# A change to a kernel

A Trainium2 kernel in raw Bass. Each change is traced through the code before it is run; then its result is given, and at the end why.

## The inputs

From the reference program:

~~~python
D_MODEL = 1024
BATCH = 1
SEQ = 1024
DEPTH = 1
CTX_LEN = 256
GRID_W = 64
D_MIX = D_MODEL
HEAD_DIM = 64
D_ATTN = D_MIX // 2
N_Q_HEADS = D_ATTN // HEAD_DIM
N_KV_HEADS = 2
Q_PER_KV = N_Q_HEADS // N_KV_HEADS
D_KV = N_KV_HEADS * HEAD_DIM
D_LRU = D_MIX - D_ATTN
LRU_BLOCKS = 8
LRU_BLOCK = D_LRU // LRU_BLOCKS
CONV_W = 4
CONV_PAD_LEFT = 2
RG_C = 8.0
ROPE_THETA = 10000.0
ROPE_FREQS = HEAD_DIM // 4
Q_BLOCK = 128
D_IN = D_ATTN + 2 * D_KV + 2 * D_LRU
PEER_HEADS = 8
PEER_NKEYS = 128
PEER_N = PEER_NKEYS * PEER_NKEYS
PEER_DKEY = 256
PEER_TOPK = 16
PEER_CHUNK = 128
N_MOD = 6
EPS = 1e-6
kernel_name = "hybrid_rglru_gqa_peer_prefix_dit"
_drawn_inputs = setup_inputs
def setup_inputs(seed: int = 0) -> dict:
    key = jax.random.key(seed)
    ks = jax.random.split(key, 26)
    f32 = jnp.float32
    def nrm(k, shape, scale):
        return jax.random.normal(k, shape, f32) * scale
    def gain(k, n):
        return 1.0 + 0.02 * jax.random.normal(k, (DEPTH, n), f32)
    a0 = jax.random.uniform(ks[25], (DEPTH, 2, D_LRU), f32, 0.9, 0.999)
    rg_lambda = jnp.log(a0) - jnp.log1p(-a0)
    return {
        "x": nrm(ks[0], (BATCH, SEQ, D_MODEL), 1.0),
        "c": nrm(ks[1], (BATCH, D_MODEL), 1.0),
        "ctx": nrm(ks[2], (BATCH, CTX_LEN, D_MODEL), 1.0),
        "c_ctx": nrm(ks[3], (D_MODEL,), 1.0),
        "w_mod": nrm(ks[4], (DEPTH, D_MODEL, N_MOD * D_MODEL), 0.5 * D_MODEL ** -0.5),
        "b_mod": nrm(ks[5], (DEPTH, N_MOD * D_MODEL), 0.01),
        "g_pre_mix": gain(ks[6], D_MODEL),
        "g_post_mix": gain(ks[7], D_MODEL),
        "g_pre_ffn": gain(ks[8], D_MODEL),
        "g_post_ffn": gain(ks[9], D_MODEL),
        "w_in": nrm(ks[10], (DEPTH, D_MODEL, D_IN), D_MODEL ** -0.5),
        "q_norm_g": gain(ks[11], HEAD_DIM),
        "k_norm_g": gain(ks[12], HEAD_DIM),
        "conv_w": nrm(ks[13], (DEPTH, CONV_W, D_LRU), CONV_W ** -0.5),
        "conv_b": nrm(ks[14], (DEPTH, D_LRU), 0.01),
        "rg_wa": nrm(ks[15], (DEPTH, 2, LRU_BLOCKS, LRU_BLOCK, LRU_BLOCK), LRU_BLOCK ** -0.5),
        "rg_ba": nrm(ks[16], (DEPTH, 2, D_LRU), 0.01),
        "rg_wi": nrm(ks[17], (DEPTH, 2, LRU_BLOCKS, LRU_BLOCK, LRU_BLOCK), LRU_BLOCK ** -0.5),
        "rg_bi": nrm(ks[18], (DEPTH, 2, D_LRU), 0.01),
        "rg_lambda": rg_lambda,
        "w_out": nrm(ks[19], (DEPTH, D_MIX, D_MODEL), D_MIX ** -0.5),
        "peer_wq": nrm(ks[20], (DEPTH, D_MODEL, PEER_HEADS * PEER_DKEY), D_MODEL ** -0.5),
        "peer_subkeys": nrm(ks[21], (DEPTH, PEER_HEADS, 2, PEER_NKEYS, PEER_DKEY // 2), (PEER_DKEY // 2) ** -0.5),
        "peer_u": nrm(ks[22], (DEPTH, PEER_N, D_MODEL), D_MODEL ** -0.5),
        "peer_v": nrm(ks[23], (DEPTH, PEER_N, D_MODEL), D_MODEL ** -0.5),
    }
def setup_inputs(seed=0):
    import zlib
    import numpy as np
    out = dict(_drawn_inputs(seed))
    spreads = {}
    factors = {'g_post_ffn': 8.0, 'q_norm_g': 8.0, 'k_norm_g': 8.0, 'rg_ba': 8.0, 'rg_bi': 6.926}
    for name, (base, spread) in spreads.items():
        noise = np.random.default_rng([zlib.crc32(name.encode()), seed]).standard_normal(out[name].shape)
        drawn = base * np.exp(spread * noise) if base else spread * noise
        out[name] = __import__('jax').numpy.asarray(drawn.astype(out[name].dtype))
    for name, factor in factors.items():
        out[name] = (out[name] * factor).astype(out[name].dtype)
    return out
~~~

## The kernel

This version passes the check below. Parts that the changes do not touch are left out, as marked.

~~~python
from contextlib import ExitStack
import numpy as np
import concourse.bass as bass
from concourse import mybir
ALU = mybir.AluOpType
ACT = mybir.ActivationFunctionType
AX = mybir.AxisListType.X
F32 = mybir.dt.float32
U32 = mybir.dt.uint32
P = 128
D = 1024
KT = D // P
SEQ, CTX = 1024, 256
GRID_W = 64
NX, NC_ = SEQ // P, CTX // P
NTOK = NX + NC_
HD = 64
NQ, NKV = 8, 2
D_ATTN = NQ * HD
D_KV = NKV * HD
D_LRU = 512
LF = D_LRU // P
D_IN = D_ATTN + 2 * D_KV + 2 * D_LRU
QKV = D_ATTN + 2 * D_KV
CONV_W, PADL = 4, 2
GAP = 3
XLW = PADL + CTX + GAP + SEQ + 1
LW = CTX + GAP + SEQ
RG_C = 8.0
KEYS = CTX + SEQ
PH, NK, DK = 8, 128, 128
TOPK = 16
SLOTS = PH * TOPK
RING = 8
DIAGS = 4
EPS = 1e-6
NEG = -3.0e38
GELU_C, GELU_K = 0.044715, 0.7978845608028654
ATT_T = 3 * NQ
FRONT = (("out", 0), ("out", 1), ("hxT", 0), ("q", 0), ("q", 1), ("qT", 0), ("s", 0))
LATER = (("q", 2, 2), ("q", 3, 10), ("qT", 1, 18), ("s", 1, 44))
PER_HEAD = 10
MIX_AT, XM_AT, HXT_AT, QT_AT, SIM_AT = 97, 101, 107, (120, SLOTS + 20), (124, SLOTS + 46)
TOP_AT = (SLOTS + 4, SLOTS + 49)
TOP_EVERY = 8
HEAD_START = 6
V_VEC = [j for j in range(SLOTS) if j % 2 == 1]
V_PE = [j for j in range(SLOTS) if j not in V_VEC]
RANK = {j: i for part in (V_VEC, V_PE) for i, j in enumerate(part)}
assert len(V_PE) % DIAGS == 0
PAIR_STEPS = 31
CHUNK_STEPS = 185
class Chain:
    def __init__(self, eng, sem):
        self.eng, self.sem, self.base, self.k = eng, sem, 0, 0
    def step(self, ins):
        self.k += 1
        return ins.then_inc(self.sem, 1)
    def sync(self):
        self.eng.wait_ge(self.sem, self.base + self.k)
    def link(self, ins):
        self.step(ins)
        self.sync()
    def link_alone(self, ins, passed):
        self.link(ins)
        self.eng.sem_inc(passed, 1)
    def enter(self, i, per):
        self.start = self.base + self.k
        self.per = per
        self.base, self.k = self.start + i * per, 0
    def leave(self, count):
        assert self.k == self.per, (self.k, self.per)
        self.base, self.k = self.start + count * self.per, 0
def layer(nc, t):
    with ExitStack() as ctx:
        def sb(name, shape, dt=F32):
            return ctx.enter_context(nc.sbuf_tensor(name, shape, dt))
        def sem(name):
            return ctx.enter_context(nc.semaphore(name))
# ... lines 80 to 98 left out
        ARENA = 25680
        arena = sb("arena", [P, ARENA])
        at = [0]
        def view(n, *dims):
            assert at[0] + n <= ARENA, at[0] + n
            a = arena[:, at[0]:at[0] + n]
            at[0] += n
            if dims:
                names = "abcd"[:len(dims)]
                a = a.rearrange("p (%s) -> p %s" % (" ".join(names), " ".join(names)),
                                **dict(zip(names, dims)))
            return a
# ... lines 111 to 119 left out
        XL = view(LF * XLW, LF, XLW)
        Z = view(LF * SEQ, LF, SEQ)
# ... lines 122 to 150 left out
        att = view(4 * P, 4, P)
        xm_new, xm_cur, hx_new, hx_cur = (view(D) for _ in range(4))
        mix = view(D)
        hxT = view(KT * P, KT, P)
        sc = view(8 * NK, 8, NK)
        diag = view(DIAGS * P, DIAGS, P)
        ff = hxT.rearrange("p t n -> p (t n)")
        act_, gx, wt, gate, top = (view(SLOTS) for _ in range(5))
        idxf = gx
        vacc = hx_cur
        cand = view(TOPK * TOPK)
        cnd2 = view(TOPK * TOPK)
# ... lines 163 to 170 left out
        posu = sb("posu", [P, PH, TOPK], U32)
        idx_new = sb("idx_new", [P, SLOTS], U32)
        idx_u = sb("idx_u", [P, SLOTS], U32)
        idx_v = sb("idx_v", [P, SLOTS], U32)
        psum = ctx.enter_context(nc.psum_tensor("psum", [P, 8 * 512], F32))
        def bank(b, n=1):
            return psum[:, 512 * b:512 * (b + n)]
        q_scr = nc.dram_tensor("q_scr", (NX, P, 4 * P), F32, kind="Internal").ap()
        l_scr = nc.dram_tensor("l_scr", (LF, P, SEQ), F32, kind="Internal").ap()
        S = {n: sem(n) for n in (
# ... lines 181 to 191 left out
            "xm_var", "xm_sd", "hx_ready", "hxT_ready", "hxT_even", "hxT_odd", "q_ready", "q_out",
            "qT_ready", "qT_even", "qT_odd", "s_ready", "s_even", "s_odd", "gate_in", "gate_exp", "top_passed", "idx_ready",
            "xm_moved", "idx_taken", "u_opened", "v_opened", "u_used", "v_used", "vv_used", "gelu_in", "gelu_tanh", "w_ready", "diag_ready",
            "ffn_ready", "ffn_sq", "ffn_var", "ffn_sd", "ffn_read", "out_ready", "out_stored")}
# ... lines 196 to 198 left out
        def _(sp):
# ... lines 200 to 203 left out
            def mod_block(n):
                if n >= 2:
                    sp.wait_ge(S["wm_used"], n - 1)
                sp.dma_start(wm[:, n % 2, :, :], wmv[:, :, 512 * n:512 * n + 512])\
                    .then_inc(S["wm_loaded%d" % (n % 2)], 16)
# ... lines 209 to 239 left out
            sp.wait_ge(S["lru_ready"], LF * NTOK // 2)
            sp.wait_ge(S["z_ready"], LF * NX // 2)
            sp.dma_start(wq, t["wq"].rearrange("(t p) n -> p t n", p=P)).then_inc(S["wq_loaded"], 16)
            for f in range(LF):
# ... lines 244 to 246 left out
            def load_front(n, first):
                if not first:
                    sp.wait_ge(S["scores_ready"], NQ * n)
                sp.dma_start(qc, q_scr[bass.ds(n, 1)].rearrange("o p (j c) -> (o p) j c", j=4))\
                    .then_inc(S["q_loaded"], 16)
                if not first:
                    sp.wait_ge(S["out_half"], 2 * n)
                sp.dma_start(wo, wov[:, :, 0:512]).then_inc(S["wo_loaded"], 16)
                sp.dma_start(lc, l_scr[:, :, bass.ds(n * P, P)].rearrange("f p c -> p f c"))\
                    .then_inc(S["l_loaded"], 16)
            def load_rest(n, first):
                if not first:
                    sp.wait_ge(S["xm_moved"], n)
                sp.dma_start(xm_new, t["xin"][bass.ds(n + NC_, 1)].rearrange("o p d -> (o p) d"))\
                    .then_inc(S["xc_loaded"], 16)
                sp.wait_ge(S["out_half"], 2 * n + 1)
                sp.dma_start(wo, wov[:, :, 512:D]).then_inc(S["wo_loaded"], 16)
            def store(c):
                sp.wait_ge(S["out_ready"], c + 1)
                sp.dma_start(t["out"][bass.ds(c, 1)].rearrange("o p d -> (o p) d"), ff)\
                    .then_inc(S["out_stored"], 16)
                sp.wait_ge(S["out_stored"], 16 * c + 16)
                sp.sem_inc(S["ff_free"], 1)
            sp.sem_inc(S["ff_free"], 1)
            sp.wait_ge(S["q_stored"], 16 * NX)
            sp.wait_ge(S["lru_stored"], 16 * LF)
            load_front(0, True)
            load_rest(0, True)
            load_front(1, False)
            with sp.Fori(1, NX - 1) as n:
                load_rest(n, False)
                load_front(n + 1, False)
                store(n - 1)
            load_rest(NX - 1, False)
            store(NX - 2)
            store(NX - 1)
            sp.wait_ge(S["out_stored"], 16 * NX)
            sp.wait_ge(S["q_stored"], 16 * NX)
            sp.wait_ge(S["lru_stored"], 16 * LF)
        @block.gpsimd
        def _(pool):
            ch = Chain(pool, S["pool_chain"])
            ch.link(nc.gpsimd.memset(ident[:, :], 0.0))
            ch.link(nc.gpsimd.affine_select(out=ident[:, :], in_=ident[:, :], compare_op=ALU.not_equal, fill=1.0,
                                            base=0, pattern=[[-1, P]], channel_multiplier=1))
            nc.gpsimd.memset(ones, 1.0).then_inc(S["consts_made"], 1)
            nc.gpsimd.iota(iota16[:, :], pattern=[[1, TOPK]], base=0, channel_multiplier=0,
                           allow_small_or_imprecise_dtypes=True).then_inc(S["consts_made"], 1)
            pool.wait_ge(S["modc_ready"], 1)
            pool.wait_ge(S["wm_used"], 12)
            nc.gpsimd.memset(XL, 0.0).then_inc(S["bd_zeroed"], 1)
            nc.gpsimd.memset(bd, 0.0).then_inc(S["bd_zeroed"], 1)
            pool.sem_inc(S["q_free"], 1)
            with pool.Fori(0, NX) as x:
                pool.wait_ge(S["q_staged"], x + 1)
                pool.sem_inc(S["q_opened"], 1)
                pool.dma_start(q_scr[bass.ds(x, 1)].rearrange("o p n -> (o p) n"), qst)\
                    .then_inc(S["q_stored"], 16)
                pool.wait_ge(S["q_stored"], 16 * x + 16)
                pool.sem_inc(S["q_free"], 1)
            pool.sem_inc(S["v_used"], len(V_PE))
            pool.sem_inc(S["vv_used"], len(V_VEC))
            def v_free(c, j):
                if j in V_VEC:
                    pool.wait_ge(S["vv_used"], c * len(V_VEC) + RANK[j] + 1)
                else:
                    pool.wait_ge(S["v_used"], c * len(V_PE) + RANK[j] + 1)
            pool.wait_ge(S["lru_stored"], 16 * LF)
            pool.wait_ge(S["q_stored"], 16 * NX)
            def gather(table, idx, j, r):
                pool.indirect_dma_start(ring[:, r, :], None, t[table],
                                        bass.IndirectOffsetOnAxis(idx[:, j:j + 1], 0)).then_inc(got[r], 16)
            with pool.Fori(0, NX) as c:
                pool.wait_ge(S["idx_ready"], c + 1)
                pool.sem_inc(S["u_opened"], 1)
                ch.enter(c, 2)
                ch.link(nc.gpsimd.tensor_copy(idx_u[:, :], idx_new[:, :]))
                pool.sem_inc(S["idx_taken"], 1)
                for j in range(SLOTS):
                    if j < RING:
                        v_free(c, SLOTS - RING + j)
                    else:
                        pool.wait_ge(S["u_used"], c * SLOTS + j - RING + 1)
                    pool.sem_inc(S["u_opened"], 1)
                    gather("u", idx_u, j, j % RING)
                v_free(c, V_PE[-1])
                pool.sem_inc(S["v_opened"], 1)
                v_free(c, V_VEC[-1])
                pool.sem_inc(S["v_opened"], 1)
                ch.link(nc.gpsimd.tensor_copy(idx_v[:, :], idx_u[:, :]))
                for j in range(SLOTS):
                    if j < RING:
                        pool.wait_ge(S["u_used"], c * SLOTS + SLOTS - RING + j + 1)
                    else:
                        v_free(c + 1, j - RING)
                    pool.sem_inc(S["v_opened"], 1)
                    gather("v", idx_v, j, j % RING)
            ch.leave(NX)
        def wait(eng, name, val):
            if isinstance(val, int) and val <= 0:
                return
            eng.wait_ge(S[name], val)
        @block.scalar
        def _(act):
            ch = Chain(act, S["act_chain"])
            A = nc.scalar.activation
# ... lines 353 to 415 left out
            def probs(n, h):
                a, b = 44 + h % 2, 46 + h % 2
                act.wait_ge(S["negmax_ready"], n * NQ + h + 1)
                wait(act, "pt_ready", n * ATT_T + 3 * h)
                A(pr, psum[:, 0:KEYS], ACT.Exp, scale=HD ** -0.5, bias=small[:, a:a + 1],
                  accum_out=small[:, b:b + 1]).then_inc(S["probs_ready"], 1)
            def att_step(n, h):
                for g in range(3):
                    k = 4 if g < 2 else 2
                    act.wait_ge(S["pt_ready"], n * ATT_T + 3 * h + g + 1)
                    A(pT[:, 4 * g:4 * g + k, :], bank(3 + (3 * h + g) % 2)[:, 0:k * P], ACT.Copy)\
                        .then_inc(S["pt_out"], 1)
                if h + 1 < NQ:
                    probs(n, h + 1)
                act.wait_ge(S["pv_ready"], n * NQ + h + 1)
                o = 64 * (h % 2)
                A(att[o:o + 64, h // 2, :], bank(5)[0:64, 128 * (h % 2):128 * (h % 2) + 128], ACT.Copy)\
                    .then_inc(S["att_ready"], 1)
            def post(n, step, i):
                if (step, i) == ("out", 1):
                    act.wait_ge(S["out_half"], 2 * n + 2)
                    wait(act, "idx_ready", n)
                    A(mix, psum[:, 0:D], ACT.Square, accum_out=small[:, 48:49]).then_inc(S["mix_sq"], 1)
                    act.wait_ge(S["mix_var"], n + 1)
                    A(small[:, 49:50], small[:, 49:50], ACT.Sqrt).then_inc(S["mix_sd"], 1)
                    act.wait_ge(S["xm_ready"], n + 1)
                    A(mix, xm_new, ACT.Square, accum_out=small[:, 48:49]).then_inc(S["xm_sq"], 1)
                    act.wait_ge(S["xm_var"], n + 1)
                    A(small[:, 49:50], small[:, 49:50], ACT.Sqrt).then_inc(S["xm_sd"], 1)
                elif step == "hxT":
                    act.wait_ge(S["hxT_ready"], n + 1)
                    wait(act, "ff_free", n)
                    A(hxT[:, 4:8, :], bank(4), ACT.Copy).then_inc(S["hxT_odd"], 1)
                elif step == "q":
                    act.wait_ge(S["q_ready"], 4 * n + i + 1)
                    A(q_tok[:, 512 * (i % 2):512 * (i % 2) + 512], bank(i % 2), ACT.Copy).then_inc(S["q_out"], 1)
                elif step == "qT":
                    act.wait_ge(S["qT_ready"], 2 * n + i + 1)
                    A(q_T[:, 4:8, :], bank(4), ACT.Copy).then_inc(S["qT_odd"], 1)
                elif step == "s":
                    act.wait_ge(S["s_ready"], 2 * n + i + 1)
                    wait(act, "sc_used", 2 * n + i)
                    A(sc[:, 4:8, :], bank(5), ACT.Copy).then_inc(S["s_odd"], 1)
            def diags(c, lo, hi):
                if lo == 0:
                    act.wait_ge(S["w_ready"], c + 1)
                for j in range(lo, min(hi, SLOTS)):
                    if j in V_PE:
                        k = RANK[j]
                        act.wait_ge(S["v_used"], (c + 1) * len(V_PE) + k + 1 - DIAGS)
                        A(diag[:, k % DIAGS, :], ident[:, :], ACT.Copy, scale=wt[:, j:j + 1])\
                            .then_inc(S["diag_ready"], 1)
            def gates(n):
                act.wait_ge(S["gate_in"], n + 1)
                A(gate, gate, ACT.Exp).then_inc(S["gate_exp"], 1)
            def finish(c):
                act.wait_ge(S["ffn_ready"], c + 1)
                act.wait_ge(S["ff_free"], c + 1)
                A(ff, vacc, ACT.Square, accum_out=small[:, 52:53]).then_inc(S["ffn_sq"], 1)
                act.wait_ge(S["ffn_var"], c + 1)
                A(small[:, 53:54], small[:, 53:54], ACT.Sqrt).then_inc(S["ffn_sd"], 1)
            def gelu(c):
                act.wait_ge(S["gelu_in"], c + 1)
                A(gx, gx, ACT.Tanh, scale=GELU_K).then_inc(S["gelu_tanh"], 1)
            probs(0, 0)
            for h in range(NQ):
                att_step(0, h)
            for step in FRONT + LATER:
                post(0, *step[:2])
            gates(0)
            with act.Fori(0, NX - 1) as c:
                probs(c + 1, 0)
                for h in range(NQ):
                    att_step(c + 1, h)
                for step in FRONT:
                    post(c + 1, *step)
                gelu(c)
                done = 0
                for step, i, slot in LATER:
                    ahead = V_PE[RANK[next(j for j in V_PE if j >= slot)] + DIAGS]
                    diags(c, done, ahead)
                    done = ahead
                    post(c + 1, step, i)
                diags(c, done, SLOTS)
                gates(c + 1)
                finish(c)
            gelu(NX - 1)
            diags(NX - 1, 0, SLOTS)
            finish(NX - 1)
        @block.vector
        def _(dve):
            ch = Chain(dve, S["vec_chain"])
            V = nc.vector
            dve.sem_inc(S["ffn_read"], 1)
            dve.wait_ge(S["tanh_c"], 1)
            dve.wait_ge(S["consts_made"], 2)
            ch.link(V.scalar_tensor_tensor(csil, csil, 1.0, ccol, ALU.add, ALU.mult))
            ch.link(V.tensor_scalar(csil, csil, 0.5, None, ALU.mult))
            ch.step(V.tensor_copy(sil2, csil.rearrange("p i t -> p t i")))
            ch.link(V.tensor_copy(silb, csil[:, 0, :].unsqueeze(2).broadcast_to([P, KT, P])))
            dve.sem_inc(S["silu_ready"], 1)
            def mod_row(n):
                dve.wait_ge(S["wm_used"], n + 1)
                src, at_ = bank(n % 2), slice(512 * (n % 2), 512 * (n % 2) + 512)
                if n < 4:
                    ins = V.tensor_copy(rowm[0:2, 512 * n:512 * n + 512], src[0:2, :])
                elif n < 6:
                    ins = V.tensor_tensor(G1[:, at_], src, G1[:, at_], ALU.mult)
                elif n < 8:
                    ins = V.tensor_copy(B2[:, at_], src)
                elif n < 10:
                    ins = V.scalar_tensor_tensor(A2[:, at_], src, 1.0, A2[:, at_], ALU.add, ALU.mult)
# ... lines 528 to 555 left out
            def pair(m, latent):
# ... lines 557 to 561 left out
                ch.link(V.reciprocal(small[:, 4:6], small[:, 2:4]))
                ch.step(V.tensor_scalar(xp[:, 0, :], xp[:, 0, :], small[:, 4:5], None, ALU.mult))
                V.tensor_scalar(xp[:, 1, :], xp[:, 1, :], small[:, 5:6], None, ALU.mult)\
                    .then_inc(S["xn_ready"], 1)
                sc_, sh_ = (0, 1) if latent else (2, 3)
# ... lines 567 to 596 left out
                            def half_of(ap, which, heads=k_):
                                ap = ap.rearrange("p (h x s f) -> p h x s f", x=2, s=2, f=16)
                                return ap[:, :, :, which, :]
# ... lines 600 to 630 left out
            lb = lrub[:, :, :, :].rearrange("p d g f -> p (d g f)")
            ch.step(V.tensor_scalar(lb, lb, 0.5, None, ALU.mult))
            dve.wait_ge(S["lam_exp"], 1)
            ch.link(V.tensor_scalar(lt[:, 2, :], lt[:, 1, :], 2.0, None, ALU.add))
            ch.link(V.reciprocal(lt[:, 2, :], lt[:, 2, :]))
            ch.link(V.tensor_tensor(lt[:, 1, :], lt[:, 1, :], lt[:, 2, :], ALU.mult))
            ch.link(V.tensor_tensor(lt[:, 2, :], lt[:, 1, :], lt[:, 1, :], ALU.mult))
            ch.link(V.tensor_scalar(lt[:, 3, :], lt[:, 2, :], 1.0 / 17, None, ALU.mult))
            for k in range(15, 1, -2):
                ch.link(V.scalar_tensor_tensor(lt[:, 3, :], lt[:, 3, :], 1.0 / k, lt[:, 2, :], ALU.add, ALU.mult))
            ch.link(V.scalar_tensor_tensor(lt[:, 3, :], lt[:, 3, :], 1.0, lt[:, 1, :], ALU.add, ALU.mult))
            ch.link(V.tensor_scalar(lt[:, 4, :], lamf, -1.0, 0.0, ALU.mult, ALU.max))
            ch.link(V.scalar_tensor_tensor(lt[:, 4, :], lt[:, 3, :], 2.0, lt[:, 4, :], ALU.mult, ALU.add))
            ch.link(V.tensor_scalar(lruk[:, :], lt[:, 4, :], -RG_C / 2, None, ALU.mult))
            dve.sem_inc(S["lruk_ready"], 1)
            lx = slice(CTX + GAP, LW)
# ... lines 647 to 688 left out
                dve.sem_inc(S["lru_out"], 1)
                dve.sem_inc(S["lru_used"], 1)
            def negmax(n, h):
                a = 44 + h % 2
                dve.wait_ge(S["scores_ready"], n * NQ + h + 1)
                ch.link(V.tensor_reduce(small[:, a:a + 1], psum[:, 0:KEYS], AX, ALU.max))
                V.tensor_scalar(small[:, a:a + 1], small[:, a:a + 1], -HD ** -0.5, None, ALU.mult)\
                    .then_inc(S["negmax_ready"], 1)
            def att_step(n, h):
                b = 46 + h % 2
                dve.wait_ge(S["probs_ready"], n * NQ + h + 1)
                ch.link(V.reciprocal(small[:, b:b + 1], small[:, b:b + 1]))
                V.tensor_scalar(pr, pr, small[:, b:b + 1], None, ALU.mult).then_inc(S["probs_normed"], 1)
                if h + 1 < NQ:
                    negmax(n, h + 1)
            def root(count, at_, sq, var, sd):
                dve.wait_ge(S[sq], count)
                V.tensor_scalar(small[:, at_ + 1:at_ + 2], small[:, at_:at_ + 1], 1.0 / D, EPS,
                                ALU.mult, ALU.add).then_inc(S[var], 1)
                dve.wait_ge(S[sd], count)
                ch.link(V.reciprocal(small[:, at_ + 2:at_ + 3], small[:, at_ + 1:at_ + 2]))
            def top16(vals, idx, src, scratch):
                passed = S["top_passed"]
                ch.link_alone(V.max(vals[:, 0:8], src), passed)
                ch.step(V.max_index(idx[:, 0:8], vals[:, 0:8], src))
                ch.link_alone(V.match_replace(scratch, vals[:, 0:8], src, NEG), passed)
                ch.link_alone(V.max(vals[:, 8:16], scratch), passed)
                ch.link_alone(V.max_index(idx[:, 8:16], vals[:, 8:16], scratch), passed)
            def retrieve(n, u, fill, open_half):
                for j in range(4):
                    fill(TOP_AT[u] + TOP_EVERY * j)
                    dve.sem_inc(S["top_passed"], 1)
                    h = 4 * u + j
                    for p_ in range(2):
                        top16(tv[:, p_, :], ixu[:, h, p_, :], sc[:, 2 * j + p_, :], tk)
                    ch.link(V.tensor_tensor(cand.rearrange("p (a b) -> p a b", a=TOPK),
                                            tv[:, 0, :].unsqueeze(2).broadcast_to([P, TOPK, TOPK]),
                                            tv[:, 1, :].unsqueeze(1).broadcast_to([P, TOPK, TOPK]), ALU.add))
                    dve.sem_inc(S["top_passed"], 1)
                    top16(top[:, TOPK * h:TOPK * h + TOPK], posu[:, h, :], cand, cnd2)
                dve.sem_inc(S["sc_used"], 1)
                if u == 0:
                    open_half(1)
                fill(TOP_AT[u] + TOP_EVERY * 4)
                hs = slice(4 * u, 4 * u + 4)
                ch.step(V.tensor_scalar(pabu[:, 0], posu[:, hs, :], 4, None, ALU.logical_shift_right))
                ch.link(V.tensor_scalar(pabu[:, 1], posu[:, hs, :], 15, None, ALU.bitwise_and))
                for p_ in range(2):
                    ch.link(V.tensor_tensor(
                        oneh.rearrange("p h k a -> p (h k) a"),
                        pabu[:, p_].rearrange("p h k -> p (h k)").unsqueeze(2).broadcast_to([P, 4 * TOPK, TOPK]),
                        iota16[:, :].unsqueeze(1).broadcast_to([P, 4 * TOPK, TOPK]), ALU.is_equal))
                    ch.link(V.tensor_tensor(oneh, oneh, ixu[:, hs, p_, :].unsqueeze(2)
                                            .broadcast_to([P, 4, TOPK, TOPK]), ALU.mult))
                    ch.link(V.tensor_reduce(selv[:, p_], oneh, AX, ALU.add))
                if u == 0:
                    wait(dve, "idx_taken", n)
                ch.link(V.scalar_tensor_tensor(idxf[:, 64 * u:64 * u + 64],
                                               selv[:, 0].rearrange("p h k -> p (h k)"), float(NK),
                                               selv[:, 1].rearrange("p h k -> p (h k)"), ALU.mult, ALU.add))
                ch.link(V.tensor_copy(idx_new[:, 64 * u:64 * u + 64], idxf[:, 64 * u:64 * u + 64]))
            def post(n, fill):
                fill(MIX_AT)
                root(n + 1, 48, "mix_sq", "mix_var", "mix_sd")
                ch.link(V.scalar_tensor_tensor(mix, psum[:, 0:D], small[:, 50:51], G1, ALU.mult, ALU.mult))
                dve.wait_ge(S["xc_loaded"], 16 * n + 16)
                ch.link(V.tensor_tensor(xm_new, xm_new, mix, ALU.add))
                dve.sem_inc(S["xm_ready"], 1)
                fill(XM_AT)
                root(n + 1, 48, "xm_sq", "xm_var", "xm_sd")
                ch.link(V.scalar_tensor_tensor(hx_new, xm_new, small[:, 50:51], A2, ALU.mult, ALU.mult))
                ch.link(V.tensor_tensor(hx_new, hx_new, B2, ALU.add))
                dve.sem_inc(S["hx_ready"], 1)
                fill(HXT_AT)
                dve.wait_ge(S["hxT_ready"], n + 1)
                wait(dve, "ff_free", n)
                V.tensor_copy(hxT[:, 0:4, :], bank(3)).then_inc(S["hxT_even"], 1)
                def open_half(u):
                    fill(QT_AT[u])
                    dve.wait_ge(S["qT_ready"], 2 * n + u + 1)
                    V.tensor_copy(q_T[:, 0:4, :], bank(3)).then_inc(S["qT_even"], 1)
                open_half(0)
                for u in range(2):
                    fill(SIM_AT[u])
                    dve.wait_ge(S["s_ready"], 2 * n + u + 1)
                    ch.link(V.tensor_copy(sc[:, 0:4, :], bank(2)))
                    dve.sem_inc(S["s_even"], 1)
                    dve.wait_ge(S["s_odd"], 2 * n + u + 1)
                    dve.sem_inc(S["top_passed"], 1)
                    retrieve(n, u, fill, open_half)
                t3 = top.rearrange("p (h k) -> p h k", k=TOPK)
                g3 = gate.rearrange("p (h k) -> p h k", k=TOPK)
                V.tensor_tensor(g3, t3, t3[:, :, 0:1].broadcast_to([P, PH, TOPK]), ALU.subtract)\
                    .then_inc(S["gate_in"], 1)
                dve.sem_inc(S["idx_ready"], 1)
            def gates(n):
                g3 = gate.rearrange("p (h k) -> p h k", k=TOPK)
                dve.wait_ge(S["gate_exp"], n + 1)
                ch.link(V.tensor_reduce(small[:, 56:64], g3, AX, ALU.add))
                ch.link(V.reciprocal(small[:, 56:64], small[:, 56:64]))
                ch.link(V.tensor_tensor(g3, g3, small[:, 56:64].unsqueeze(2).broadcast_to([P, PH, TOPK]), ALU.mult))
            def move():
                ch.step(V.tensor_copy(xm_cur, xm_new))
                ch.link(V.tensor_copy(hx_cur, hx_new))
                dve.sem_inc(S["xm_moved"], 1)
            def u_slots(c, lo, hi, tokens):
                for j in range(lo, hi):
                    r = j % RING
                    dve.wait_ge(got[r], c * (16 * 2 * SLOTS // RING) + 16 * (j // RING + 1))
                    V.tensor_tensor_reduce(ring[:, r, :], ring[:, r, :], tokens, 1.0, 0.0, ALU.mult, ALU.add,
                                           act_[:, j:j + 1]).then_inc(S["u_used"], 1)
            def weights(c):
                dve.wait_ge(S["u_used"], c * SLOTS + SLOTS)
                ch.link(V.tensor_tensor(gx, act_, act_, ALU.mult))
                ch.link(V.tensor_scalar(gx, gx, GELU_C, 1.0, ALU.mult, ALU.add))
                V.tensor_tensor(gx, gx, act_, ALU.mult).then_inc(S["gelu_in"], 1)
                dve.wait_ge(S["v_used"], c * len(V_PE) + len(V_PE))
                ch.link(V.scalar_tensor_tensor(wt, act_, 0.5, gate, ALU.mult, ALU.mult))
                dve.wait_ge(S["gelu_tanh"], c + 1)
                ch.link(V.scalar_tensor_tensor(wt, gx, 1.0, wt, ALU.add, ALU.mult))
                dve.sem_inc(S["w_ready"], 1)
            def v_slots(c, lo, hi):
                for j in range(lo, hi):
                    if j not in V_VEC:
                        continue
                    r, k = j % RING, RANK[j]
                    if k:
                        dve.wait_ge(S["vv_used"], c * len(V_VEC) + len(V_VEC) + k)
                    dve.wait_ge(got[r], c * (16 * 2 * SLOTS // RING) + 16 * (SLOTS // RING + j // RING + 1))
                    if k == 0:
                        ins = V.tensor_scalar(vacc, ring[:, r, :], wt[:, j:j + 1], None, ALU.mult)
                    else:
                        ins = V.scalar_tensor_tensor(vacc, ring[:, r, :], wt[:, j:j + 1], vacc, ALU.mult, ALU.add)
                    ins.then_inc(S["vv_used"], 1)
            def finish(c):
                dve.wait_ge(S["vv_used"], (c + 2) * len(V_VEC))
                dve.wait_ge(S["v_used"], (c + 2) * len(V_PE))
                ch.link(V.tensor_tensor(vacc, bank(6, 2), vacc, ALU.add))
                dve.sem_inc(S["ffn_read"], 1)
                dve.sem_inc(S["ffn_ready"], 1)
                root(c + 1, 52, "ffn_sq", "ffn_var", "ffn_sd")
                ch.link(V.scalar_tensor_tensor(ff, vacc, small[:, 54:55], G2, ALU.mult, ALU.mult))
                ch.link(V.tensor_tensor(ff, ff, xm_cur, ALU.add))
                dve.sem_inc(S["out_ready"], 1)
            negmax(0, 0)
            for h in range(NQ):
                att_step(0, h)
            post(0, lambda upto: None)
            u_slots(0, 0, HEAD_START, hx_new)
            gates(0)
            move()
            with dve.Fori(0, NX - 1) as c:
                ch.enter(c, CHUNK_STEPS)
                done = [HEAD_START]
                def fill(upto):
                    lo, hi = done[0], min(upto, 2 * SLOTS)
                    if hi <= lo:
                        return
                    u_slots(c, lo, min(hi, SLOTS), hx_cur)
                    if lo < SLOTS <= hi:
                        weights(c)
                    v_slots(c, max(lo - SLOTS, 0), hi - SLOTS)
                    done[0] = hi
                negmax(c + 1, 0)
                for h in range(NQ):
                    fill(PER_HEAD * (h + 1))
                    att_step(c + 1, h)
                post(c + 1, fill)
                fill(2 * SLOTS)
                u_slots(c + 1, 0, HEAD_START, hx_new)
                gates(c + 1)
                finish(c)
                move()
            ch.leave(NX - 1)
            u_slots(NX - 1, HEAD_START, SLOTS, hx_cur)
            weights(NX - 1)
            v_slots(NX - 1, 0, SLOTS)
            finish(NX - 1)
        @block.tensor
        def _(pe):
            M = nc.tensor.matmul
            T = nc.tensor.transpose
            pe.wait_ge(S["consts_made"], 2)
            def mod_block(n):
                w = 2 if n < 4 else P
                wait(pe, "mod_out", n - 1)
                pe.wait_ge(S["wm_loaded%d" % (n % 2)], 16 * (n // 2 + 1))
                out = bank(n % 2)[0:w, :]
                M(out, lhsT=ones[0:1, 0:w], rhs=bmod[0:1, 512 * n:512 * n + 512], start=True, stop=False)
                for kt in range(KT):
                    lhs = sil2[:, kt, :] if n < 4 else silb[:, kt, :]
                    ins = M(out, lhsT=lhs, rhs=wm[:, n % 2, kt, :], start=False, stop=(kt == KT - 1))
                ins.then_inc(S["wm_used"], 1)
            pe.wait_ge(S["silu_ready"], 1)
            pe.wait_ge(S["bmod_loaded"], 16)
            for n in range(4):
                mod_block(n)
            pe.wait_ge(S["mod_out"], 4)
            for j in range(2 * KT):
                ins = T(bank(2)[:, 2 * j:2 * j + 2], rowm[0:2, j * P:(j + 1) * P], ident[0:2, 0:2])
            ins.then_inc(S["modT_ready"], 1)
            for n in range(4, 12):
                mod_block(n)
            pe.wait_ge(S["mod_out"], 12)
            pe.wait_ge(S["w_in_loaded"], 16)
            def pair(m, latent):
# ... lines 895 to 951 left out
            def scores(n, h):
                if h == 0:
                    pe.wait_ge(S["q_loaded"], 16 * n + 16)
                    wait(pe, "s_even", 2 * n)
                    wait(pe, "s_odd", 2 * n)
                wait(pe, "probs_ready", n * NQ + h)
                o = 64 * (h % 2)
                for b in range(0, KEYS, 512):
                    w = min(512, KEYS - b)
                    ins = M(psum[:, b:b + w], lhsT=qc[o:o + 64, h // 2, :], rhs=kT[o:o + 64, h // 4, b:b + w],
                            start=True, stop=True)
                ins.then_inc(S["scores_ready"], 1)
            def att_step(n, h):
                if h + 1 < NQ:
                    scores(n, h + 1)
                pe.wait_ge(S["probs_normed"], n * NQ + h + 1)
                for g in range(3):
                    l = 3 * h + g
                    wait(pe, "pt_out", n * ATT_T + l - 1)
                    for j in range(4 if g < 2 else 2):
                        kt = 4 * g + j
                        ins = T(bank(3 + l % 2)[:, j * P:(j + 1) * P], pr[:, kt * P:(kt + 1) * P], ident[:, :])
                    ins.then_inc(S["pt_ready"], 1)
                wait(pe, "att_ready", n * NQ + h - 1)
                for g in range(3):
                    l = 3 * h + g
                    pe.wait_ge(S["pt_out"], n * ATT_T + l + 1)
                    for kt in range(4 * g, 4 * g + (4 if g < 2 else 2)):
                        ins = M(bank(5)[0:64, 128 * (h % 2):128 * (h % 2) + 128],
                                lhsT=v[:, kt, 64 * (h // 4):64 * (h // 4) + 64], rhs=pT[:, kt, :],
                                start=(kt == 0), stop=(kt == NTOK - 1))
                ins.then_inc(S["pv_ready"], 1)
            def post(n, step, i):
                if step == "out":
                    if i == 0:
                        pe.wait_ge(S["att_ready"], n * NQ + NQ)
                        pe.wait_ge(S["l_loaded"], 16 * n + 16)
                    pe.wait_ge(S["wo_loaded"], 32 * n + 16 + 16 * i)
                    for kt in range(KT):
                        ins = M(bank(i), lhsT=att[:, kt, :] if kt < 4 else lc[:, kt - 4, :], rhs=wo[:, kt, :],
                                start=(kt == 0), stop=(kt == KT - 1))
                    ins.then_inc(S["out_half"], 1)
                elif step == "hxT":
                    pe.wait_ge(S["hx_ready"], n + 1)
                    for kt in range(KT):
                        ins = T(psum[:, 1536 + kt * P:1536 + (kt + 1) * P], hx_new[:, kt * P:(kt + 1) * P], ident[:, :])
                    ins.then_inc(S["hxT_ready"], 1)
                elif step == "q":
                    pe.wait_ge(S["hxT_even"], n + 1)
                    pe.wait_ge(S["hxT_odd"], n + 1)
                    pe.wait_ge(S["wq_loaded"], 16)
                    pe.wait_ge(S["sub_loaded"], 16)
                    for kt in range(KT):
                        ins = M(bank(i % 2), lhsT=hxT[:, kt, :], rhs=wq[:, kt, 512 * i:512 * i + 512],
                                start=(kt == 0), stop=(kt == KT - 1))
                    ins.then_inc(S["q_ready"], 1)
                elif step == "qT":
                    pe.wait_ge(S["q_out"], 4 * n + 2 * i + 2)
                    for j in range(8):
                        ins = T(psum[:, 1536 + j * P:1536 + (j + 1) * P], q_tok[:, j * P:(j + 1) * P], ident[:, :])
                    ins.then_inc(S["qT_ready"], 1)
                elif step == "s":
                    pe.wait_ge(S["qT_even"], 2 * n + i + 1)
                    pe.wait_ge(S["qT_odd"], 2 * n + i + 1)
                    if i:
                        pe.wait_ge(S["s_even"], 2 * n + i)
                        pe.wait_ge(S["s_odd"], 2 * n + i)
                    for j in range(8):
                        ins = M(bank(2 if j < 4 else 5)[:, (j % 4) * P:(j % 4 + 1) * P], lhsT=q_T[:, j, :],
                                rhs=skT[:, 8 * i + j, :], start=True, stop=True)
                    ins.then_inc(S["s_ready"], 1)
            def v_slots(c, lo, hi):
                if lo == 0:
                    pe.wait_ge(S["ffn_read"], c + 1)
                for j in range(lo, hi):
                    if j not in V_PE:
                        continue
                    r, k = j % RING, RANK[j]
                    pe.wait_ge(S["diag_ready"], c * len(V_PE) + k + 1)
                    pe.wait_ge(got[r], c * (16 * 2 * SLOTS // RING) + 16 * (SLOTS // RING + j // RING + 1))
                    for b in range(2):
                        ins = M(bank(6 + b), lhsT=diag[:, k % DIAGS, :], rhs=ring[:, r, 512 * b:512 * b + 512],
                                start=(k == 0), stop=(k == len(V_PE) - 1))
                    ins.then_inc(S["v_used"], 1)
            scores(0, 0)
            for h in range(NQ):
                att_step(0, h)
            for step in FRONT + LATER:
                post(0, *step[:2])
            with pe.Fori(0, NX - 1) as c:
                scores(c + 1, 0)
                for h in range(NQ):
                    att_step(c + 1, h)
                for step in FRONT:
                    post(c + 1, *step)
                done = 0
                for step, i, slot in LATER:
                    v_slots(c, done, slot)
                    done = slot
                    post(c + 1, step, i)
                v_slots(c, done, SLOTS)
            v_slots(NX - 1, 0, SLOTS)
def _rope_tables():
    f = np.float32
    nf = HD // 4
    inv = f(10000.0) ** (-np.arange(nf, dtype=f) / f(nf))
    pos = np.arange(SEQ)
    ang = np.stack([(pos // GRID_W).astype(f)[:, None] * inv, (pos % GRID_W).astype(f)[:, None] * inv], 1)
    cos, sin = np.cos(ang), np.sin(ang)
    cos = np.stack([cos, cos], 2).reshape(SEQ, HD)
    sin = np.stack([-sin, sin], 2).reshape(SEQ, HD)
    cos = np.concatenate([np.ones((CTX, HD), f), cos])
    sin = np.concatenate([np.zeros((CTX, HD), f), sin])
    return [np.ascontiguousarray(a.reshape(NTOK, P, HD).transpose(1, 0, 2).astype(f)) for a in (cos, sin)]
def kernel(**inputs):
    import concourse.bacc as bacc
    from concourse.bass_utils import run_bass_kernel_spmd as run
    one = {n: np.ascontiguousarray(np.asarray(a)) for n, a in inputs.items()}
    cos, sin = _rope_tables()
    def cols(a):
        return np.moveaxis(a.reshape(a.shape[:-1] + (-1, P)), -1, 0)
    arrays = {
        "xin": np.concatenate([one["ctx"][0], one["x"][0]]).reshape(NTOK, P, D),
        "c": one["c"].reshape(D), "c_ctx": one["c_ctx"], "w_mod": one["w_mod"][0], "b_mod": one["b_mod"],
        "g_pre_mix": cols(one["g_pre_mix"][0]), "g_post_mix": one["g_post_mix"], "g_pre_ffn": one["g_pre_ffn"],
        "g_post_ffn": one["g_post_ffn"], "w_in": one["w_in"][0], "q_norm_g": one["q_norm_g"],
        "k_norm_g": one["k_norm_g"],
        "conv_w": cols(one["conv_w"][0]).transpose(0, 2, 1), "conv_b": cols(one["conv_b"][0]),
        "lru_bias": np.stack([cols(one["rg_ba"][0]), cols(one["rg_bi"][0])], 2),
# ... lines 1081 to 1086 left out
    t = {n: nc.dram_tensor("in_" + n, a.shape, F32, kind="ExternalInput").ap() for n, a in arrays.items()}
    t["out"] = nc.dram_tensor("out", (NX, P, D), F32, kind="ExternalOutput").ap()
# ... lines 1089 to 1093 left out
~~~

## The check

Each version is built for the chip and then run in the instruction-level simulator with its race detector on. The run must end, and the outputs must be finite and agree with the reference within bounds. A version can fail by a data race, a semaphore race, a deadlock, NaN or inf, wrong values, a read of memory that it has not written, or a refusal by the build. The simulator fills memory that was never written with NaN and refuses most reads of bytes that still belong to an earlier tile.

## Change 1, to the kernel above

~~~diff
--- before.py
+++ after.py
@@ -37,13 +37,14 @@
 NEG = -3.0e38
 GELU_C, GELU_K = 0.044715, 0.7978845608028654
 ATT_T = 3 * NQ
-FRONT = (("out", 0), ("out", 1), ("hxT", 0), ("q", 0), ("q", 1), ("qT", 0), ("s", 0))
-LATER = (("q", 2, 2), ("q", 3, 10), ("qT", 1, 18), ("s", 1, 44))
-PER_HEAD = 10
-MIX_AT, XM_AT, HXT_AT, QT_AT, SIM_AT = 97, 101, 107, (120, SLOTS + 20), (124, SLOTS + 46)
+AFTER = (("out", 0), ("out", 1), ("hxT", 0), ("q", 0), ("q", 1), ("qT", 0), ("s", 0), ("q", 2), ("q", 3), ("qT", 1),
+         ("s", 1))
+PER_HEAD = 8
+MIX_AT, XM_AT, HXT_AT, QT_AT, SIM_AT = 93, 97, 103, (118, SLOTS + 28), (121, SLOTS + 46)
 TOP_AT = (SLOTS + 4, SLOTS + 49)
 TOP_EVERY = 8
-HEAD_START = 6
+LAST_SIM = 44
+HEAD_START = (5, 7)
 V_VEC = [j for j in range(SLOTS) if j % 2 == 1]
 V_PE = [j for j in range(SLOTS) if j not in V_VEC]
 RANK = {j: i for part in (V_VEC, V_PE) for i, j in enumerate(part)}
@@ -480,23 +481,20 @@
             probs(0, 0)
             for h in range(NQ):
                 att_step(0, h)
-            for step in FRONT + LATER:
-                post(0, *step[:2])
+            for step in AFTER:
+                post(0, *step)
             gates(0)
             with act.Fori(0, NX - 1) as c:
                 probs(c + 1, 0)
                 for h in range(NQ):
                     att_step(c + 1, h)
-                for step in FRONT:
+                for step in AFTER[:-1]:
                     post(c + 1, *step)
                 gelu(c)
-                done = 0
-                for step, i, slot in LATER:
-                    ahead = V_PE[RANK[next(j for j in V_PE if j >= slot)] + DIAGS]
-                    diags(c, done, ahead)
-                    done = ahead
-                    post(c + 1, step, i)
-                diags(c, done, SLOTS)
+                ahead = V_PE[RANK[next(j for j in V_PE if j >= LAST_SIM)] + DIAGS]
+                diags(c, 0, ahead)
+                post(c + 1, *AFTER[-1])
+                diags(c, ahead, SLOTS)
                 gates(c + 1)
                 finish(c)
             gelu(NX - 1)
@@ -720,7 +718,11 @@
                     dve.sem_inc(S["top_passed"], 1)
                     h = 4 * u + j
                     for p_ in range(2):
+                        if p_:
+                            fill(TOP_AT[u] + TOP_EVERY * j + 3)
+                            dve.sem_inc(S["top_passed"], 1)
                         top16(tv[:, p_, :], ixu[:, h, p_, :], sc[:, 2 * j + p_, :], tk)
+                    fill(TOP_AT[u] + TOP_EVERY * j + 5)
                     ch.link(V.tensor_tensor(cand.rearrange("p (a b) -> p a b", a=TOPK),
                                             tv[:, 0, :].unsqueeze(2).broadcast_to([P, TOPK, TOPK]),
                                             tv[:, 1, :].unsqueeze(1).broadcast_to([P, TOPK, TOPK]), ALU.add))
@@ -734,6 +736,7 @@
                 ch.step(V.tensor_scalar(pabu[:, 0], posu[:, hs, :], 4, None, ALU.logical_shift_right))
                 ch.link(V.tensor_scalar(pabu[:, 1], posu[:, hs, :], 15, None, ALU.bitwise_and))
                 for p_ in range(2):
+                    fill(TOP_AT[u] + TOP_EVERY * 4 + 3 * p_)
                     ch.link(V.tensor_tensor(
                         oneh.rearrange("p h k a -> p (h k) a"),
                         pabu[:, p_].rearrange("p h k -> p (h k)").unsqueeze(2).broadcast_to([P, 4 * TOPK, TOPK]),
@@ -741,6 +744,7 @@
                     ch.link(V.tensor_tensor(oneh, oneh, ixu[:, hs, p_, :].unsqueeze(2)
                                             .broadcast_to([P, 4, TOPK, TOPK]), ALU.mult))
                     ch.link(V.tensor_reduce(selv[:, p_], oneh, AX, ALU.add))
+                fill(TOP_AT[u] + TOP_EVERY * 4 + 6)
                 if u == 0:
                     wait(dve, "idx_taken", n)
                 ch.link(V.scalar_tensor_tensor(idxf[:, 64 * u:64 * u + 64],
@@ -820,12 +824,13 @@
                     else:
                         ins = V.scalar_tensor_tensor(vacc, ring[:, r, :], wt[:, j:j + 1], vacc, ALU.mult, ALU.add)
                     ins.then_inc(S["vv_used"], 1)
-            def finish(c):
+            def finish(c, between):
                 dve.wait_ge(S["vv_used"], (c + 2) * len(V_VEC))
                 dve.wait_ge(S["v_used"], (c + 2) * len(V_PE))
                 ch.link(V.tensor_tensor(vacc, bank(6, 2), vacc, ALU.add))
                 dve.sem_inc(S["ffn_read"], 1)
                 dve.sem_inc(S["ffn_ready"], 1)
+                between()
                 root(c + 1, 52, "ffn_sq", "ffn_var", "ffn_sd")
                 ch.link(V.scalar_tensor_tensor(ff, vacc, small[:, 54:55], G2, ALU.mult, ALU.mult))
                 ch.link(V.tensor_tensor(ff, ff, xm_cur, ALU.add))
@@ -834,12 +839,12 @@
             for h in range(NQ):
                 att_step(0, h)
             post(0, lambda upto: None)
-            u_slots(0, 0, HEAD_START, hx_new)
+            u_slots(0, 0, HEAD_START[1], hx_new)
             gates(0)
             move()
             with dve.Fori(0, NX - 1) as c:
                 ch.enter(c, CHUNK_STEPS)
-                done = [HEAD_START]
+                done = [HEAD_START[1]]
                 def fill(upto):
                     lo, hi = done[0], min(upto, 2 * SLOTS)
                     if hi <= lo:
@@ -855,15 +860,15 @@
                     att_step(c + 1, h)
                 post(c + 1, fill)
                 fill(2 * SLOTS)
-                u_slots(c + 1, 0, HEAD_START, hx_new)
+                u_slots(c + 1, 0, HEAD_START[0], hx_new)
                 gates(c + 1)
-                finish(c)
+                finish(c, lambda: u_slots(c + 1, *HEAD_START, hx_new))
                 move()
             ch.leave(NX - 1)
-            u_slots(NX - 1, HEAD_START, SLOTS, hx_cur)
+            u_slots(NX - 1, HEAD_START[1], SLOTS, hx_cur)
             weights(NX - 1)
             v_slots(NX - 1, 0, SLOTS)
-            finish(NX - 1)
+            finish(NX - 1, lambda: None)
         @block.tensor
         def _(pe):
             M = nc.tensor.matmul
@@ -1036,20 +1041,15 @@
             scores(0, 0)
             for h in range(NQ):
                 att_step(0, h)
-            for step in FRONT + LATER:
-                post(0, *step[:2])
+            for step in AFTER:
+                post(0, *step)
             with pe.Fori(0, NX - 1) as c:
                 scores(c + 1, 0)
                 for h in range(NQ):
                     att_step(c + 1, h)
-                for step in FRONT:
+                for step in AFTER:
                     post(c + 1, *step)
-                done = 0
-                for step, i, slot in LATER:
-                    v_slots(c, done, slot)
-                    done = slot
-                    post(c + 1, step, i)
-                v_slots(c, done, SLOTS)
+                v_slots(c, 0, SLOTS)
             v_slots(NX - 1, 0, SLOTS)
 def _rope_tables():
     f = np.float32
~~~

### Trace

1. The diff, hunk by hunk.
   - Constants: `FRONT`/`LATER` become one `AFTER` tuple. `PER_HEAD` goes 10 to 8. The fill positions `MIX_AT`…`SIM_AT` move, with `QT_AT[1]` = 156 and `SIM_AT[1]` = 174. `LAST_SIM` = 44 and `HEAD_START` = (5, 7).
   - ScalarE loop: `AFTER[:-1]` (through `("qT", 1)`), then `gelu(c)`, `diags(c, 0, ahead)`, the last `s`, and the remaining diags. It touches q_tok, q_T, diag, sc, banks 0, 1, 4, 5.
   - `retrieve`: extra `fill` calls at offsets 3 and 5 inside each head and 3, 6 after; extra `top_passed` increments.
   - `finish(c, between)`: u slots 5 and 6 of chunk c+1 run between `ffn_ready` and `root`.
   - VectorE head starts: 7 slots peeled at chunk 0, 5 before `gates`, 2 in `between`.
   - TensorE loop: all eleven `post` steps, then `v_slots(c, 0, SLOTS)`; the interleaving is removed.

2. Constants and Chain. `ahead` uses the first even j ≥ 44, which is 44, rank 22, then `V_PE[26]` = 52. `diags(c, 0, 52)` and `diags(c, 52, SLOTS)` cover all 64 even slots in order. `CHUNK_STEPS` = 185 counts `ch.link`/`ch.step`. The added fills carry no chained instruction except `weights(c)`, still called once per trip, when `lo < SLOTS <= hi`. The count is unchanged.

3. `top_passed`. Does any printed wait use it? It is only incremented in the printed lines, by `link_alone` and `dve.sem_inc`, so the added increments cannot satisfy a printed wait.

4. `finish` with `between`. Slots 5 and 6 write `act_[:, 5:7]` and ring slots 5, 6, and read `hx_new`. `weights(c)`, the last reader of `act_`, ended earlier in the same trip with a `ch.link`. The gathers wait `v_free(c+1, 125)` and `v_free(c+1, 126)`, met once chunk c's v slots are complete, which `finish` itself has waited for. `move()` follows, and `hx_new` is rewritten only in the next `post`. The first trip begins at 7 after the peeled 7; later trips begin at 7 after 5 + 2. The split closes.

5. PSUM and buffers under the new TensorE order. q2 writes bank 0 after q0's copy: `("qT", 0)` waited for `q_out` at `4n + 2`, covering both copies. q_T is rewritten by ScalarE at qT1 only after `qT_ready` reaches `2n + 2`. That increment sits behind s0's matmuls, and the Trainium skill's TensorE page says MATMULs complete in program order. Banks 3 and 4 are rewritten by qT1 after s0 waited on `qT_even` and `qT_odd`. s1 waits `s_even` and `s_odd` for banks 2 and 5. No unordered pair appears.

6. Waits that left with the interleaving. In the old loop TensorE ran v slots 0..17 before `("qT", 1)` and 18..43 before `("s", 1)`. Now none of chunk c's v slots run on TensorE before `("s", 1)` of chunk c+1. Question: what does `("s", 1)` wait on? Its line is `pe.wait_ge(S["qT_even"], 2 * n + i + 1)`. On trip c = 0, n = 1, i = 1, so it needs 4. `post(0)` supplies 2 and `open_half(0)` of `post(1)` supplies the third. The fourth comes from `open_half(1)` on VectorE, called in `retrieve(1, 0, …)` after the four-head loop.

7. What VectorE does before that fourth increment, at trip c = 0. `SIM_AT[0]` = 121 leaves u slots up to 120 done. In `retrieve`, u = 0, `TOP_AT[0]` = 132.
   - j = 0: `fill(132)` finishes u slots 121..127, runs `weights(0)`, and v slots 1, 3. `fill(135)` runs slot 5 and `fill(137)` slot 7 (hi − 128 = 9, exclusive).
   - j = 1: `fill(140)` runs v slots 9 and 11.
   - By j = 3, `fill(161)` has asked for every odd slot below 33, all ahead of `open_half(1)`.

8. Can `weights(0)` complete? It waits for `gelu_tanh`. ScalarE reaches `gelu(0)` after its qT1 copy, which needs `qT_ready` = 4. TensorE issues qT1 after q2, q3 and `q_out` = 8, none dependent on VectorE's v work. `weights` also waits `v_used` ≥ 64, which the initial `sem_inc` supplies. So `weights(0)` passes.

9. v slot 9 on VectorE waits on `got[1]` at 16 × (16 + 1 + 1) = 288, the v gather for j = 9. GpSimd issues v gathers in order. Gathers 0..7 wait only for `u_used`, which is met. For j = 8 it runs `v_free(c + 1, j - RING)` = `v_free(1, 0)`. Slot 0 is in `V_PE`, so the wait is `v_used` ≥ 1·64 + 0 + 1 = 65. The queue sits there, and gather 9 is not issued.

10. Who raises `v_used` from 64 to 65? Inside the loop only TensorE's `ins.then_inc(S["v_used"], 1)` in `v_slots(0, 0, SLOTS)`. That call now follows `("s", 1)`, which is held at `qT_even` ≥ 4 from step 6. The initial credit of 64 is fully used by the previous-chunk condition, so no spare increment exists.

11. The cycle. TensorE waits for `qT_even` = 4 from VectorE; VectorE waits at v slot 9 for a gather; GpSimd waits for `v_used` = 65; TensorE must pass `("s", 1)` to produce it. ScalarE does not break it: `diags` k = 0..3 pass with `v_used` = 64, k = 4 waits for 65. No timing choice avoids it, since each wait is on a fixed program-order successor.

12. The passing order as a check on this reading. There, `fill` before `open_half(1)` reached 156, slot 27. Gather 27 sits behind gather 26, which needs TensorE slot 18. TensorE could run through slot 43 before `("s", 1)`, and qT1 itself does not wait on VectorE's v work. That order had a way through, and the new one has none.

13. Weighing. The peeled chunk 0 uses no-op fills and should run as before; the first loop trip is then expected to stop all four compute engines at v slots 8 and 9. This is certain on every schedule. The other hunks show no earlier fault in the printed lines. The left-out lines concern setup and earlier phases and do not touch this cycle. The forecast is a deadlock.

Verdict before the run: it deadlocks (chance of passing: 2 in 100).

### Result

The version deadlocked.

~~~text
DeadlockException: Deadlock detected!
simulate(): machine quiescent with 7 timeline(s) still parked — deadlock:
  Core 0: DVE waits for PL, PL waits for PE, PE waits for DVE.
  The program has branches, so an instruction said to be still to come may never run.
  Core 0: DVE is stuck at I-6961 (TensorScalarPtr, kernel.py:825): got1 (Sem217) is 272 and must be >= 288. PL I-295 (DMACopy, kernel.py:318) adds 16 on each pass of its loop, and PL is stuck in that loop at I-1527; 31 more instructions would add to it.
  Core 0: PL is stuck at I-1527 (EventSemaphore, just before kernel.py:318): v_used (Sem203) is 64 and must be >= 65. PE I-10827 (Matmult, kernel.py:1038) would add 1, but comes 15 instructions after I-12856, where PE is stuck; 127 more instructions would add to it.
  Core 0: PE is stuck at I-12856 (FusedRegOps, just before kernel.py:1025): qT_even (Sem189) is 3 and must be >= 4. DVE I-6694 (TensorCopy, kernel.py:773) adds 1 on each pass of its loop, and DVE is stuck in that loop at I-6961; 1 more instruction would add to it.
  Core 0: SP is stuck at I-11866 (FusedRegOps, just before kernel.py:267): out_ready (Sem214) is 0 and must be >= 1. DVE I-8550 (EventSemaphore, just before kernel.py:795) would add 1, but comes 580 instructions after I-6961, where DVE is stuck; 1 more instruction would add to it.
  Core 0: ACT is stuck at I-3795 (Activation, kernel.py:467): v_used (Sem203) is 64 and must be >= 65. PE I-10827 (Matmult, kernel.py:1038) would add 1, but comes 15 instructions after I-12856, where PE is stuck; 127 more instructions would add to it.
~~~

## Trying a fix

Steps 6 to 11 found this: `got1` at 272 of 288, `v_used` at 64 of 65 and `qT_even` at 3 of 4 form the DVE, PL, PE ring. TensorE needs `v_slots(c, 0, LAST_SIM)` ahead of `AFTER[-1]`, matching ScalarE's split.

~~~diff
--- before.py
+++ after.py
@@ -1048,7 +1048,9 @@
                 for h in range(NQ):
                     att_step(c + 1, h)
-                for step in AFTER:
+                for step in AFTER[:-1]:
                     post(c + 1, *step)
-                v_slots(c, 0, SLOTS)
+                v_slots(c, 0, LAST_SIM)
+                post(c + 1, *AFTER[-1])
+                v_slots(c, LAST_SIM, SLOTS)
             v_slots(NX - 1, 0, SLOTS)
 def _rope_tables():
~~~

TensorE now runs 22 v slots before the last `s`. ScalarE's rank 25 diagonal needs exactly those 22. Gather 42 needs slots through 34 free, and VectorE's `fill(174)` asks for odd slots through 45 before `s_ready`. `qT_even` needs only the earlier `("qT", 1)`. Banks 6 and 7 stay apart from the last `s`, and no chained step is added. The remaining risk is a fault in the moved fills or `between` that the deadlock hid; it looks small. Chance of passing: 92 in 100.

The patched version passed the check.

The pass bears out the forecast and the split around `LAST_SIM`, in the simulator only, not on a chip. "`qT_even` needs only the earlier" step is false: VectorE first asks for v slots through 31, and gather 31 needs TensorE slots through 22. The patch cures the cycle but gives up running all of `AFTER` ahead of the v matmuls. Another place is VectorE: call `open_half(1)` before v slot 9 and lower `QT_AT[1]` to at most `SLOTS + 9`, since its own `fill(QT_AT[1])` would otherwise still ask for slots through 27.

## Why change 1 failed

The rule comes from the code and the message: each engine waits in its own program order, so a v matmul whose buffer release the gathers need cannot stand behind a step that needs a VectorE increment which itself comes after VectorE's wait for one of those gathers. Before the change, TensorE ran v slots through 43 ahead of `("s", 1)`, which kept the gathers moving until VectorE reached `open_half(1)`. The Trainium skill's page on hangs lists unsatisfiable semaphore waits as a cause, so a chip would hang too (not run).

The trace in hindsight. The forecast of a deadlock was right, and steps 6 to 11 decided it. Step 13 is false in "stop all four compute engines at v slots 8 and 9": by the message TensorE parks at the `qT_even` wait of `("s", 1)`, before any v slot of the trip; GpSimd and ScalarE stop over slot 8, VectorE at slot 9. Step 12's "qT1 itself does not wait on VectorE's v work" holds for its own `q_out` wait alone: in that order qT1 followed TensorE slots 0..17, and gather 16 sits behind gather 15, which needs VectorE's slot 7. That slot comes before `open_half(1)`, so the way through remains. The patched version's pass supports step 4 on `between` and step 5 on the bank order, in the simulator only.

To carry over. When interleaved work on one engine is gathered behind a later step, list what that step waits for, and follow the engine that supplies it through every wait before its increment, including in-order gathers that need the postponed work.
